# A change to a kernel

A Trainium2 kernel in raw Bass. Each change is traced through the code before it is run; then its result is given, and at the end why.

## The inputs

From the reference program:

~~~python
D_MODEL = 2048
BATCH = 1
SEQ = 256
DEPTH = 1
POOL_WINDOWS = (2, 4, 8, 16)
POOL_GROUPS = 4
POOL_GROUP_DIM = D_MODEL // 16
POOL_WIDTH = POOL_GROUPS * POOL_GROUP_DIM
GDN_HEAD_DIM = 128
GDN_HEADS = (3 * D_MODEL // 8) // GDN_HEAD_DIM
GDN_WIDTH = GDN_HEADS * GDN_HEAD_DIM
GDN_CONV = 4
GDN_CHUNK = 64
LRU_BLOCK_DIM = 128
LRU_WIDTH = D_MODEL - POOL_WIDTH - GDN_WIDTH
LRU_BLOCKS = LRU_WIDTH // LRU_BLOCK_DIM
LRU_CONV = 4
LRU_C = 8.0
IN_SIZES = (POOL_WIDTH, GDN_WIDTH, GDN_WIDTH, GDN_WIDTH, GDN_WIDTH, GDN_HEADS, GDN_HEADS, LRU_WIDTH, LRU_WIDTH)
IN_COLS = POOL_WIDTH + 4 * GDN_WIDTH + 2 * GDN_HEADS + 2 * LRU_WIDTH
D_FF = 3 * D_MODEL
FFN_CONV = 3
EPS = 1e-6
DEPTH_2 = 2
CHUNK = 64
Q_BLOCK = 128
N_BRANCH = 3
BRANCH_WIDTH = D_MODEL // 2
A_NOPE = 128
A_ROPE = 64
A_V = 128
A_HEADS = BRANCH_WIDTH // A_V
A_Q_RANK = D_MODEL // 4
A_KV_RANK = D_MODEL // 8
A_ROPE_THETA = 10000.0
B_DK = 64
B_DV = 128
B_HEADS = BRANCH_WIDTH // B_DV
B_ROT = B_DK // 4
def setup_inputs(seed=0):
    out = dict(first_inputs(seed))
    for name, value in second_inputs(seed + 1).items():
        if name != "x":
            out[name + "_2"] = value
    return out
def setup_inputs(seed=0):
    import zlib
    import numpy as np
    out = dict(_drawn_inputs(seed))
    spreads = {}
    factors = {'norm1_w': 3.225,
     'pool_b': 8.0,
     'gdn_norm_w': 5.776,
     'lru_conv_b': 2.809,
     'lru_ba': 8.0,
     'lru_bx': 8.0,
     'norm2_w': 3.378,
     'g_pre_2': 4.1,
     'a_g_cq_2': 8.0,
     'a_g_ckv_2': 8.0,
     'a_g_q_2': 8.0,
     'a_g_k_2': 8.0,
     'b_g_q_2': 8.0,
     'b_g_k_2': 8.0,
     'b_g_sub_2': 8.0,
     'c_g_q_2': 8.0,
     'c_g_k_2': 8.0,
     'c_rel_bias_2': 4.687}
    for name, (base, spread) in spreads.items():
        noise = np.random.default_rng([zlib.crc32(name.encode()), seed]).standard_normal(out[name].shape)
        drawn = base * np.exp(spread * noise) if base else spread * noise
        out[name] = jnp.asarray(drawn.astype(out[name].dtype))
    for name, factor in factors.items():
        out[name] = (out[name] * factor).astype(out[name].dtype)
    return out
~~~

## The kernel

This version passes the check below. Parts that the changes do not touch are left out, as marked.

~~~python
from contextlib import ExitStack
import concourse.bass as bass
import numpy as np
from concourse import mybir
F32 = mybir.dt.float32
F32R = mybir.dt.float32r
ALU = mybir.AluOpType
ACT = mybir.ActivationFunctionType
LN_EXP = "natural_log_exp_and_others"
GELU_TANH = "gelu_apprx_tanh_and_others"
SIGMOID = "sigmoid_and_others"
P = 128
SEQ = 256
D = 2048
KT = D // P
DFF = 3 * D
EPS = 1e-6
UNIT = KT * P
NEG = -1e30
POOL_WINDOWS = (2, 4, 8, 16)
GH = 6
GC = 64
NCHUNK = SEQ // GC
LB = 6
# ... lines 25 to 28 left out
AB_COLS = (KT - 1) * 2 * GH + P
NL = 2
NH = 8
B_GDN, B_POOL, B_LRU, B_WOUT, B_FFN = 0, 6, 7, 10, 14
# ... lines 33 to 80 left out
def build_program(nc, t, out):
    with ExitStack() as ctx:
        S = Semaphores(nc)
# ... lines 84 to 88 left out
        def at_least(eng, name, value):
            if isinstance(value, int) and value <= 0:
                return
            eng.wait_ge(S[name], value)
        raw = sb("raw", [4, UNIT])
        w_hi = sb("w_hi", [2, UNIT], F32R)
        w_lo = sb("w_lo", [2, UNIT], F32R)
# ... lines 96 to 103 left out
        rn = sb("rn", SEQ)
        tn = sb("tn", [2, 2 * SEQ])
        bank = [ctx.enter_context(nc.psum_tensor(f"bank{i}", [P, 512], F32)) for i in range(2)]
        m = [ctx.enter_context(nc.psum_tensor(f"m{i}", [P, 512], F32)) for i in range(6)]
        def load_unit(sp, n, b, src, cols=UNIT):
            at_least(sp, "lo_done", 8 * n + 2 * b - 6)
            sp.dma_start(raw[:, b, 0:cols], src).then_inc(S[f"raw_full{b}"], 16)
        def parts(cols):
            at = first_tiles(cols // P) * P
            return slice(0, at), slice(at, cols)
        def first_tiles(tiles):
            return tiles * 3 // 8
        def split_hi(act, n, b, cols=UNIT):
            at_least(act, f"raw_full{b}", 16 * n + 16)
            at_least(act, "unit_done", 4 * n + b - 1)
            for c in parts(cols):
                act.activation(w_hi[:, b % 2, c], raw[:, b, c], ACT.Copy).then_inc(S["hi_done"], 1)
        def split_hi_part(act, n, b, k, cols=UNIT):
            at_least(act, f"raw_full{b}", 16 * n + 16)
            at_least(act, "unit_done", 4 * n + b - 1)
            c = parts(cols)[k]
            act.activation(w_hi[:, b % 2, c], raw[:, b, c], ACT.Copy).then_inc(S["hi_done"], 1)
        def split_lo_part(dve, n, b, k, cols=UNIT):
            c = parts(cols)[k]
# ... lines 128 to 136 stand in the diff
        def unit(pe, n, b, act_of, outs, ready=None):
            total = sum(g[2] for g in outs)
            pe.wait_ge(S["lo_done"], 8 * n + 2 * b + 1)
            for o, t0, nt, start, stop in outs:
                for k in range(t0, t0 + nt):
                    if k == first_tiles(total):
                        pe.wait_ge(S["lo_done"], 8 * n + 2 * b + 2)
# ... lines 144 to 146 left out
                    c = slice(k * P, (k + 1) * P)
                    pe.matmul(o, w_hi[:, b % 2, c], a_hi, start=start and k == t0, stop=False)
                    pe.matmul(o, w_hi[:, b % 2, c], a_lo, start=False, stop=False)
                    last = pe.matmul(o, w_lo[:, b % 2, c], a_hi, start=False, stop=stop and k == t0 + nt - 1)
            last.then_inc(S["unit_done"], 1)
        def unit_tiles(pe, n, b, act_of, o, k0, k1, ready=None):
            for k in range(k0, k1):
                if k in (0, first_tiles(KT)):
                    pe.wait_ge(S["lo_done"], 8 * n + 2 * b + (1 if k == 0 else 2))
# ... lines 156 to 158 left out
                c = slice(k * P, (k + 1) * P)
# ... lines 160 to 164 left out
        def of(buf, base=0):
# ... lines 166 to 168 left out
        def gained_hi(act, ns, k, gain):
            act.activation(h[:, tile(k), 0:SEQ], x[:, tile(k), :], ACT.Copy, scale=gain).then_inc(S["h_hi"], 1)
        def gained_lo(dve, ns, k, gain):
            dve.wait_ge(S["h_hi"], KT * ns + k + 1)
            dve.scalar_tensor_tensor(h[:, tile(k), SEQ:2 * SEQ], x[:, tile(k), :], gain, h[:, tile(k), 0:SEQ].bitcast(F32),
                                     ALU.mult, ALU.subtract).then_inc(S["h_lo"], 1)
        def scaled(dve, dst, src):
            return dve.tensor_tensor(dst, src[:, 0:SEQ], rn[:, :], ALU.mult)
        def square_tile(act, j, k, b, gain=None):
            at_least(act, "tile_acc", (KT - 1) * j + k - 1)
            act.activation(sqx[:, b % 2, 0:SEQ].unsqueeze(1), x[:, bass.ds(k, 1), :], ACT.Square).then_inc(S["tile_sq"], 1)
            if gain is not None:
                act.activation(sqx[:, b % 2, SEQ:2 * SEQ].unsqueeze(1), x[:, bass.ds(k, 1), :], ACT.Square, scale=gain).then_inc(S["tile_sq2"], 1)
        def add_squares(pool, j, width=SEQ):
# ... lines 183 to 187 left out
            def tile(k, b):
                arrived(k)
                pool.wait_ge(S["tile_acc"], (KT - 1) * j + k)
                pool.tensor_tensor(acc, acc, sqx[:, b % 2, 0:width], ALU.add).then_inc(S["tile_acc"], 1)
            arrived(1)
            pool.tensor_tensor(acc, sqx[:, 0, 0:width], sqx[:, 1, 0:width], ALU.add).then_inc(S["tile_acc"], 2)
# ... lines 194 to 204 left out
        def factor_act(act, r, j, out):
            act.wait_ge(S["sum_mm"], j + 1)
            act.activation(out, m[0][:, 0:SEQ], ACT.Ln, bias=eps[:, 0:1], scale=1.0 / D).then_inc(S["norm_r"], 1)
            act.wait_ge(S["norm_r"], r + 1)
            act.activation(out, out, ACT.Exp, scale=-0.5).then_inc(S["norm_r"], 1)
        def normed(pe, ns):
            return lambda k: pe.wait_ge(S["h_lo"], KT * ns + k + 1)
        first_block(nc, t, ctx, S, locals())
        S.release(STREAM_SEMAPHORES)
# ... lines 214 to 221 stand in the diff
    gained_hi, gained_lo, scaled, normed, square_tile, add_squares, sum_squares, factor_act = (
        g[k] for k in ("gained_hi", "gained_lo", "scaled", "normed", "square_tile", "add_squares", "sum_squares",
                       "factor_act"))
    rn, tn, sqx = g["rn"], g["tn"], g["sqx"]
    with ExitStack() as scope:
# ... lines 227 to 232 left out
        def vec(name, k=None, n=1):
            a, cols = V1[name]
            return v1[:, a:a + cols] if k is None else v1[:, bass.ds(a + k, n)]
        ab_hi = buf("ab_hi", AB_COLS, F32R)
        ab_lo = buf("ab_lo", AB_COLS, F32R)
        sp_x = buf("sp_x", 18)
        sp_z, sp_t, sp_r, sp_e, sp = (buf(n, 18) for n in ("sp_z", "sp_t", "sp_r", "sp_e", "sp"))
        beta, gate_g, gcum, bexpg, egd = (buf(n, [2, GH]) for n in ("beta", "gate_g", "gcum", "bexpg", "egd"))
        na = buf("na", 2 * GH)
        ab_sb = buf("ab_sb", [2, 2 * GH])
# ... lines 243 to 245 left out
        sig = buf("sig", [4, SEQ])
        sq = buf("sq", [2, SEQ])
        w_ab = sq[:, :, :].rearrange("p k s -> p (k s)")[:, 0:AB_COLS]
        rs = buf("rs", [2, SEQ])
        q_t, k_t, expg, qdec = (buf(n, SEQ) for n in ("q_t", "k_t", "expg", "qdec"))
# ... lines 251 to 265 left out
        oy, zs = buf("oy", SEQ), buf("zs", SEQ)
# ... lines 267 to 280 left out
        PADW = 16
        pu = buf("pu", PADW + SEQ)
        pv = xg[:, :, :].rearrange("p k s -> p (k s)")[:, 0:2 * (PADW + SEQ)].rearrange("p (k s) -> p k s", k=2)
        pd, py = sig, pre
# ... lines 285 to 289 left out
        def _(sp_):
# ... lines 291 to 296 left out
            for b in range(1, 4):
                load_unit(sp_, 0, b, t["w1"][b, :, :])
                if b == 1:
                    sp_.dma_start(w_ab, t["w_ab"]).then_inc(S["ab_in"], 16)
            sp_.dma_start(masks[:, :], t["masks"]).then_inc(S["masks_in"], 16)
# ... lines 302 to 307 left out
        def _(pool):
# ... lines 309 to 315 left out
            pool.tensor_tensor(acc, sqx[:, 0, :], sqx[:, 1, :], ALU.add).then_inc(S["norm_add"], 2)
            for c in range(2, 8):
                pool.wait_ge(S["norm_sq"], c + 1)
                pool.wait_ge(S["norm_add"], c)
                pool.tensor_tensor(acc, acc, sqx[:, c % 2, :], ALU.add).then_inc(S["norm_add"], 1)
# ... lines 321 to 324 left out
            def silu(i, k):
                pool.wait_ge(S["silu_r"], 4 * i + k + 1)
                pool.tensor_tensor(pre[:, k, :] if k < 3 else zs[:, :], pre[:, k, :], sig[:, k, :], ALU.mult).then_inc(S["silu"], 1)
            def gate_head(j):
                pool.wait_ge(S["silu"], 4 * j + 4)
                pool.wait_ge(S["oy"], j + 1)
# ... lines 331 to 351 stand in the diff
                pool.dma_start(gw[:, :, :, :], t["gw"][i, :, :, :, :]).then_inc(S["gw_in"], 16)
            def gated_input(i):
                pool.wait_ge(S["lru_g"], i + 1)
                pool.tensor_tensor(lg[i][:, :, 1, :], lg[i][:, :, 1, :], conv_of[i][:, :, :], ALU.mult).then_inc(S["lru_b"], 1)
# ... lines 356 to 364 left out
        def _(act):
# ... lines 366 to 368 left out
            for c in range(4):
                act.wait_ge(S[f"x_in{c}"], 16)
                for k in range(4 * c, 4 * c + 4):
                    gained_hi(act, 0, k, vec("norm1", k))
                if c == 0:
                    split_hi(act, 0, 0)
# ... lines 375 to 377 left out
            def first_factor():
                act.wait_ge(S["ab_in"], 16)
                act.activation(ab_hi[:, :], w_ab, ACT.Copy).then_inc(S["ab_hi"], 1)
                act.wait_ge(S["norm_mm"], 1)
                act.activation(rn[:, :], m[0][:, 0:SEQ], ACT.Ln, bias=eps[:, 0:1], scale=1.0 / D).then_inc(S["norm_r"], 1)
                act.wait_ge(S["norm_r"], 1)
                act.activation(rn[:, :], rn[:, :], ACT.Exp, scale=-0.5).then_inc(S["norm_r"], 1)
            def sigmoid(i, b):
# ... lines 386 to 388 left out
                act.activation(sig[:, b, :], sig[:, b, :], ACT.Exp, scale=-1.0).then_inc(S["silu_r"], 1)
            def take(i, b):
                act.wait_ge(S["u_done"], 4 * i + b + 1)
                at_least(act, ("k_normed", "k_normed", "kv_tr")[b], i)
                act.activation(pre[:, b, :], sig[:, b, :], ACT.Copy,
                               scale=vec("gdn_conv", i * 12 + 4 * b + 3)).then_inc(S["tap0"], 1)
            def take_z(i):
                act.wait_ge(S["u_done"], 4 * i + 4)
                act.activation(sig[:, 3, :], pre[:, 3, :], ACT.Exp, scale=-1.0).then_inc(S["silu_e"], 1)
            def inverse_sigmoid(i, b):
                act.wait_ge(S["conv"], 9 * i + 3 * b + 3)
                act.activation(sig[:, b, :], pre[:, b, :], ACT.Exp, scale=-1.0).then_inc(S["silu_e"], 1)
            def activate(i, b):
                inverse_sigmoid(i, b)
                sigmoid(i, b)
            def squares(i):
                act.wait_ge(S["silu"], 4 * i + 2)
                act.activation(sq[:, :, :], pre[:, 0:2, :], ACT.Square).then_inc(S["qk_sq"], 1)
            def head_side(i):
                def side(k):
                    if k == 0:
                        split_hi(act, i, 1)
                        sigmoid(i - 1, 3)
                    elif k == 1:
                        take(i, 0)
                        split_hi(act, i, 2)
                        activate(i, 0)
                        take(i, 1)
                        split_hi(act, i, 3)
                    elif k == 2:
                        activate(i, 1)
                        take(i, 2)
                        split_hi(act, i + 1, 0)
                        squares(i)
                    elif k == 3:
                        inverse_sigmoid(i, 2)
                    elif k == 4:
                        sigmoid(i, 2)
                        take_z(i)
# ... lines 428 to 437 left out
            def norm_factor(j):
                act.wait_ge(S["qk_ss"], j + 1)
                act.activation(rs[:, :, :], m[0][:, :].rearrange("p (k s) -> p k s", k=2), ACT.Ln,
                               bias=eps[:, 0:1]).then_inc(S["qk_ln"], 1)
                act.wait_ge(S["qk_ln"], j + 1)
                act.activation(rs[:, :, :], rs[:, :, :], ACT.Exp, scale=-0.5).then_inc(S["qk_rs"], 1)
            def decay_rows(j):
                act.wait_ge(S["grow"], j + 1)
                act.activation(expg[:, :], m[2][:, 0:SEQ], ACT.Exp).then_inc(S["expg"], 1)
            def decay_exponentials(j):
                act.wait_ge(S["dec"], 2 * j + 2)
                act.activation(dec[:, :], dec[:, :], ACT.Exp).then_inc(S["edec"], 1)
# ... lines 450 to 453 left out
            def mix(j, side, more=True):
                side(0)
                act.wait_ge(S["kv_tr"], j + 1)
                for k, (src, col) in enumerate(((0, egd), (0, bexpg), (2, beta))):
                    for p in range(2):
                        act.activation(kcols[:, 2 * k + p, :], m[1][:, (src + p) * P:(src + p + 1) * P], ACT.Copy,
                                       scale=col[:, p, bass.ds(j, 1)]).then_inc(S["kcols"], 1)
                side(1)
# ... lines 462 to 465 left out
                side(2)
                act.wait_ge(S["o_done"], j + 1)
                act.activation(osq[:, :], m[3][:, 0:SEQ], ACT.Square).then_inc(S["osq"], 1)
                side(3)
                if more:
                    decay_rows(j + 1)
                act.wait_ge(S["oss"], j + 1)
                act.activation(ors[:, :], m[4][:, 0:SEQ], ACT.Ln, bias=eps[:, 0:1], scale=1.0 / P).then_inc(S["oln"], 1)
                act.wait_ge(S["oln"], j + 1)
                act.activation(ors[:, :], ors[:, :], ACT.Exp, scale=-0.5).then_inc(S["ors"], 1)
                if more:
                    norm_factor(j + 1)
                    decay_exponentials(j + 1)
# ... lines 479 to 510 stand in the diff
            def gate_exponentials(i):
                if i > 0:
                    act.preload_act_table_set(LN_EXP)
                if i == 1:
                    act.wait_ge(S["mix_lo"], GH + 4)
                at_least(act, "lru_h", 2 * i - 2)
                for s in range(2):
                    act.wait_ge(S["gate_mm"], 2 * i + s + 1)
                    for k in range(2):
                        act.activation(lg[i][:, s, k, :], m[s][:, k * SEQ:(k + 1) * SEQ], ACT.Exp, scale=-1.0,
                                       bias=neg_b[:, bass.ds(k * LB + 2 * i + s, 1)]).then_inc(S["lru_ge"], 1)
            def decays(i):
                act.wait_ge(S["lru_g1"], i + 1)
                act.activation(lg[i], lg[i], ACT.Ln).then_inc(S["lru_gln"], 1)
                act.wait_ge(S["lru_gln"], i + 1)
                act.activation(lg[i], lg[i], ACT.Exp, scale=-1.0).then_inc(S["lru_g"], 1)
                act.wait_ge(S["lru_scales"], 2)
                act.wait_ge(S["lru_g"], i + 1)
                at_least(act, "lru_h", 2 * i)
                for s in range(2):
                    act.activation(la[:, s, :], lg[i][:, s, 0, :], ACT.Exp,
                                   scale=decay_cols[:, 2 * i + s:2 * i + s + 1]).then_inc(S["lru_a"], 1)
            def roots(i):
                act.preload_act_table_set(GELU_TANH)
                at_least(act, "lru_bi", i)
                for s in range(2):
                    act.activation(lt[:, s, :], lg[i][:, s, 0, :], ACT.Tanh,
                                   scale=decay_cols[:, LB + 2 * i + s:LB + 2 * i + s + 1]).then_inc(S["lru_t"], 1)
# ... lines 539 to 545 left out
            def conv_tap(i, s):
# ... lines 547 to 549 left out
                act.activation(conv_of[i][:, s, :], lru_in[s], ACT.Identity, bias=vec("lru_cb", blk),
                               scale=vec("lru_conv", blk * 4 + 3)).then_inc(S["ltap0"], 1)
# ... lines 552 to 595 left out
            def ffn_third(third, last, opening=False):
                n0 = B_FFN + third * FFN_BODIES
                def up(i, first):
                    n = n0 + i
                    for s in range(2):
# ... lines 601 to 607 left out
                        act.activation(fg[:, s, :], pre[:, s, :], ACT.Copy,
                                       scale=vec("ffn_conv", 3 * pair + 2)).then_inc(S["ftap0"], 1)
# ... lines 610 to 636 left out
        def _(dve):
            dve.wait_ge(S["v1_in"], 16)
            for k in range(KT):
                gained_lo(dve, 0, k, vec("norm1", k))
                if k == 3:
                    split_lo(dve, 0, 0)
            dve.tensor_tensor(vec("pre0"), vec("pre0"), vec("final"), ALU.mult).then_inc(S["pre_gain"], 1)
            dve.tensor_scalar(neg_b[:, :], v1[:, V1["lru_ba"][0]:V1["lru_ba"][0] + 2 * LB], -1.0, None, ALU.mult).then_inc(S["neg_b"], 1)
            def take(i, b):
                dve.wait_ge(S["unit_done"], 4 * i + b + 1)
                if isinstance(i, int) and i == 0:
                    dve.wait_ge(S["norm_r"], 2)
                at_least(dve, "silu", 4 * i if b == 3 else 4 * i + b - 3)
                scaled(dve, pre[:, 3, :] if b == 3 else sig[:, b, :], bank[b % 2]).then_inc(S["u_done"], 1)
            def tap(i, b, d):
                if d == 1:
                    dve.wait_ge(S["tap0"], 3 * i + b + 1)
                else:
                    dve.wait_ge(S["conv"], 9 * i + 3 * b + d - 1)
                dve.scalar_tensor_tensor(pre[:, b, d:], sig[:, b, 0:SEQ - d], vec("gdn_conv", i * 12 + 4 * b + 3 - d),
                                         pre[:, b, d:], ALU.mult, ALU.add).then_inc(S["conv"], 1)
            def one_plus(i, b):
                dve.wait_ge(S["silu_e"], 4 * i + b + 1)
                dve.tensor_scalar(sig[:, b, :], sig[:, b, :], 1e18, 1.0, ALU.min, ALU.add).then_inc(S["silu_1p"], 1)
            def gate_columns(j, p):
                at_least(dve, "grow", j)
                dve.tensor_scalar(gb[:, p, :], ones, gate_g[:, p, bass.ds(j, 1)], None, ALU.mult).then_inc(S["gb"], 1)
                dve.tensor_scalar(gb[:, 2 + p, :], ones, beta[:, p, bass.ds(j, 1)], None, ALU.mult).then_inc(S["gb"], 1)
# ... lines 665 to 708 stand in the diff
                dve.wait_ge(S["unit_done"], 4 * B_POOL + b + 1)
                at_least(dve, "pool_d", b)
                scaled(dve, pu[:, PADW:], bank[b % 2]).then_inc(S["pool_u"], 1)
            def window_sum(b):
# ... lines 713 to 715 left out
                while at < w:
                    dst = pv[:, k % 2, :]
                    ins = dve.tensor_tensor(dst[:, PADW:], src[:, PADW:], src[:, PADW - at:PADW + SEQ - at], ALU.add)
                    ins.then_inc(S["pool_s"], 1)
                    pool_steps[0] += 1
                    dve.wait_ge(S["pool_s"], pool_steps[0])
                    src, at, k = dst, 2 * at, k + 1
                dve.tensor_tensor(pd[:, b, :], src[:, PADW:], pcnt[:, b, :], ALU.mult).then_inc(S["pool_m"], 1)
                dve.wait_ge(S["pool_m"], b + 1)
# ... lines 725 to 755 stand in the diff
                dve.scalar_tensor_tensor(q_t[:, :], pre[:, 0, :], float(P) ** -0.5, rs[:, 0, :], ALU.mult, ALU.mult).then_inc(S["q_normed"], 1)
                dve.tensor_tensor(k_t[:, :], pre[:, 1, :], rs[:, 1, :], ALU.mult).then_inc(S["k_normed"], 1)
            def turned():
                dve.transpose(tu_flat[:, 0:SEQ], tu_flat[:, SEQ:2 * SEQ]).then_inc(S["t_turned"], 1)
            def decays(j):
                dve.wait_ge(S["grow"], j + 1)
                dve.wait_ge(S["expg"], j + 1)
                for p in range(2):
                    dve.tensor_scalar(dec[:, p * P:(p + 1) * P], m[2][:, p * P:(p + 1) * P],
                                      gcum[:, p, bass.ds(j, 1)], 0.0, ALU.subtract, ALU.min).then_inc(S["dec"], 1)
            def decay_blocks(j):
                dve.wait_ge(S["edec"], j + 1)
                dec2 = dec[:, :].rearrange("p (k s) -> p k s", k=2)
                dve.tensor_tensor(dd[:, 1, :, :], dec2, upto.unsqueeze(1).broadcast_to([P, 2, P]), ALU.mult).then_inc(S["decm"], 1)
                dve.wait_ge(S["decm"], j + 1)
                dve.tensor_tensor(dd[:, 0, :, :], dd[:, 1, :, :], m[2][:, SEQ:2 * SEQ].rearrange("p (k s) -> p k s", k=2),
                                  ALU.mult).then_inc(S["decb"], 1)
            def mix(j, side, more=True):
# ... lines 774 to 783 left out
                dve.wait_ge(S["a1"], j + 1)
                dve.tensor_tensor(odd, high_blocks(ident, 1).unsqueeze(1).broadcast_to([P, 2, GC, 1]), odd,
                                  ALU.subtract).then_inc(S["u1"], 1)
                dve.wait_ge(S["u_even"], j + 1)
# ... lines 788 to 795 stand in the diff
                    b = 2 << lev
                    dve.tensor_tensor(low_blocks(xm[:, lev, :, :].rearrange("p k s -> p (k s)"), b),
                                      m[0][:, 0:P].rearrange("p (g c) -> p g c", c=b),
                                      level[lev].rearrange("p (g c) -> p g c", c=b), ALU.mult).then_inc(S["xm"], 1)
                    side("product", lev)
                    dve.wait_ge(S["ltu"], k + 1)
                    grown = high_blocks(tu_flat[:, SEQ:2 * SEQ], b)
                    dve.tensor_tensor(grown, grown, m[4][:, 0:P].rearrange("p (g c) -> p g c", c=b),
                                      ALU.subtract).then_inc(S["tu"], 1)
                    if lev < 4:
# ... lines 806 to 811 stand in the diff
                    r = slice(64 * (n % 2), 64 * (n % 2) + 64)
                    if n == 0:
                        dve.tensor_copy(vn[r, 0, :], wu[r, 1, 0, :]).then_inc(S["vn"], 1)
                    else:
# ... lines 816 to 821 stand in the diff
                        else:
                            dve.scalar_tensor_tensor(state[:, :], state[:, :], expg[:, GC * n + GC - 1:GC * n + GC],
                                                     m[5][:, 0:P], ALU.mult, ALU.add).then_inc(S["state"], 1)
                        side("state", n)
                side("chunks")
                side("sums")
                if more:
                    decays(j + 1)
                dve.wait_ge(S["ors"], j + 1)
                at_least(dve, "mix_hi", j)
                dve.scalar_tensor_tensor(oy[:, :], m[3][:, 0:SEQ], vec("gdn_norm"), ors[:, :], ALU.mult,
                                         ALU.mult).then_inc(S["oy"], 1)
                side("out")
                if more:
                    qk_normed(j + 1)
                    decay_blocks(j + 1)
                dve.wait_ge(S["mix_hi"], j + 1)
                dve.tensor_tensor(mixed[:, bass.ds(MIX_GDN + j, 1), SEQ:2 * SEQ], oy[:, :].unsqueeze(1),
                                  mixed[:, bass.ds(MIX_GDN + j, 1), 0:SEQ].bitcast(F32), ALU.subtract).then_inc(S["mix_lo"], 1)
            step = [0]
            def chain(ins):
                step[0] += 1
                ins.then_inc(S["gate_step"], 1)
                dve.wait_ge(S["gate_step"], step[0])
            def gate_logs():
                dve.wait_ge(S["ab_tok"], 1)
                chain(dve.tensor_copy(ab_sb[:, :, :].rearrange("p k c -> p (k c)"), m[1][:, 0:24]))
                chain(dve.tensor_tensor(sp_x[:, 0:12].rearrange("p (k c) -> p k c", k=2), ab_sb[:, :, 0:GH],
                                        vec("dt_bias").rearrange("p (k c) -> p k c", k=2), ALU.add))
                chain(dve.tensor_scalar(sp_x[:, 12:18], vec("lru_lam"), -1.0, None, ALU.mult))
                chain(dve.tensor_scalar(sp_r[:, :], sp_x[:, :], -1.0, None, ALU.mult))
                dve.tensor_tensor(sp_t[:, :], sp_x[:, :], sp_r[:, :], ALU.min).then_inc(S["sp_abs"], 1)
                dve.wait_ge(S["sp_e"], 1)
                chain(dve.tensor_scalar(sp_t[:, :], sp_e[:, :], 2.0, None, ALU.add))
                chain(dve.reciprocal(sp_r[:, :], sp_t[:, :]))
                chain(dve.tensor_tensor(sp_z[:, :], sp_e[:, :], sp_r[:, :], ALU.mult))
                chain(dve.tensor_tensor(sp_t[:, :], sp_z[:, :], sp_z[:, :], ALU.mult))
                chain(dve.tensor_scalar(sp_r[:, :], sp_t[:, :], 1.0 / 19, None, ALU.mult))
                for k in (17, 15, 13, 11, 9, 7, 5, 3):
                    chain(dve.scalar_tensor_tensor(sp_r[:, :], sp_r[:, :], 1.0 / k, sp_t[:, :], ALU.add, ALU.mult))
                chain(dve.scalar_tensor_tensor(sp_r[:, :], sp_r[:, :], 1.0, sp_z[:, :], ALU.add, ALU.mult))
                chain(dve.tensor_scalar(sp_r[:, :], sp_r[:, :], 2.0, None, ALU.mult))
                chain(dve.scalar_tensor_tensor(sp[:, :], sp_x[:, :], 0.0, sp_r[:, :], ALU.max, ALU.add))
                chain(dve.tensor_scalar(sp[:, 12:18], sp[:, 12:18], LRU_C, None, ALU.mult))
                dve.wait_ge(S["a_exp"], 1)
                flat = gate_g[:, :, :].rearrange("p k c -> p (k c)")
# ... lines 868 to 914 stand in the diff
            def pooled(b):
                dve.wait_ge(S["pool_mm"], b + 1)
                dve.tensor_scalar(py[:, b, :], m[b % 2][:, 0:SEQ], vec("pool_b", b), vec("pool_scale", b), ALU.add,
                                  ALU.mult).then_inc(S["pool_y"], 1)
            def pooled_lo(b):
                dve.wait_ge(S["mix_hi"], GH + b + 1)
                dve.tensor_tensor(mixed[:, MIX_POOL + b, SEQ:2 * SEQ], py[:, b, :], mixed[:, MIX_POOL + b, 0:SEQ].bitcast(F32),
                                  ALU.subtract).then_inc(S["mix_lo"], 1)
# ... lines 923 to 926 left out
            def conv(i, s):
                blk = 2 * i + s
                dve.wait_ge(S["ltap0"], blk + 1)
                for d in (1, 2, 3):
                    if d > 1:
                        dve.wait_ge(S["lconv"], 3 * blk + d - 1)
                    dve.scalar_tensor_tensor(conv_of[i][:, s, d:], lru_in[s][:, 0:SEQ - d], vec("lru_conv", blk * 4 + 3 - d),
                                             conv_of[i][:, s, d:], ALU.mult, ALU.add).then_inc(S["lconv"], 1)
# ... lines 935 to 938 left out
            def gates(i):
                dve.wait_ge(S["lru_ge"], 4 * i + 4)
                lg_f = lg[i].rearrange("p a k s -> p (a k s)")
                dve.tensor_scalar(lg_f, lg_f, 1e18, 1.0, ALU.min, ALU.add).then_inc(S["lru_g1"], 1)
            def multipliers(i):
                dve.wait_ge(S["lru_m"], i + 1)
                fl = "p k s -> p (k s)"
                dve.scalar_tensor_tensor(lt[:, :, :].rearrange(fl), la.rearrange(fl), 1.0, lt[:, :, :].rearrange(fl),
                                         ALU.add, ALU.mult).then_inc(S["lru_m2"], 1)
# ... lines 948 to 953 left out
            def recur(i):
                dve.wait_ge(S["lru_bi"], i + 1)
                at_least(dve, "mix_lo", GH + 4 + i)
                for s in range(2):
                    dve.tensor_tensor_scan(lh[:, s, :], la[:, s, :], lg[i][:, s, 1, :], 0.0, ALU.mult, ALU.add).then_inc(S["lru_h"], 1)
# ... lines 959 to 961 left out
            def recur_lo(i):
                dve.wait_ge(S["mix_hi"], GH + 4 + i + 1)
# ... lines 964 to 1304 left out
BR_A, BR_B, BR_C = 0, 1, 2
# ... lines 1306 to 1326 left out
def hybrid_layers(nc, t, out, ctx, S, g):
    sb, at_least, first_tiles = g["sb"], g["at_least"], g["first_tiles"]
    load_unit, split_hi, split_lo, split_lo_part, unit, unit_tiles, of = (
        g[k] for k in ("load_unit", "split_hi", "split_lo", "split_lo_part", "unit", "unit_tiles", "of"))
    x, h, ident, ones, ones64, eps, shared = (g[k] for k in ("x", "h", "ident", "ones", "ones64", "eps", "shared"))
    bank, m, sqx, tn, rn, mid = (g[k] for k in ("bank", "m", "sqx", "tn", "rn", "mixed"))
    w_hi, w_lo, first_tiles = (g[k] for k in ("w_hi", "w_lo", "first_tiles"))
# ... lines 1334 to 1336 left out
    with ExitStack() as scope:
# ... lines 1338 to 1348 left out
        sig = buf("sig2", [2, SEQ])
# ... lines 1350 to 1366 left out
        oy = buf("oy2", SEQ)
# ... lines 1368 to 1370 left out
        def vec(l, name, n=None):
            a, cols = V2[name]
            return v2[:, bass.ds(l * V2_COLS + V2_AT + a, n or cols)]
# ... lines 1374 to 1566 left out
        def _(act):
# ... lines 1568 to 1582 left out
            def squares(T, k, src, dst):
                act.wait_ge(S["h_ss"], T)
                act.activation(dst[:, k, :], src, ACT.Square).then_inc(S["h_sq"], 1)
            def norm(br, T, B=None):
# ... lines 1587 to 1590 left out
                act.activation(rs, m[0 if br == BR_A else 2][:, :].rearrange("p (k s) -> p k s", k=2), ACT.Ln, bias=eps[:, 0:1],
                               scale=1.0 / (64 if br == BR_B else P)).then_inc(S["h_ln"], 1)
# ... lines 1593 to 1690 left out
            def values(l, br, two, n, T):
# ... lines 1692 to 1694 left out
                for tok in range(2):
                    act.activation(v_tok[:, :, tok * P:(tok + 1) * P],
                                   m[tok][:, 0:SEQ].rearrange("p (e s) -> p e s", e=2), ACT.Copy,
                                   scale=rn_t[:, 2 * tok:2 * tok + 1]).then_inc(S["v_half"], 1)
# ... lines 1699 to 1802 left out
        def _(dve):
# ... lines 1804 to 1834 left out
            def maxima(br, T, B):
                dve.wait_ge(S["p_tr"], T)
                for c in range(2 if br == BR_B else 1):
# ... lines 1838 to 1843 left out
                    for k, (a, b) in enumerate(((0, P), (P, 3 * P))):
                        ins = dve.tensor_tensor_reduce(sc[:, c, a:b], m[3 + c][:, a:b], msk[:, a:b], 1.0, -3.0e38, ALU.add,
# ... lines 1846 to 2102 left out
        def _(pe):
# ... lines 2104 to 2145 left out
            def product(T, ready, at, e, o):
# ... lines 2147 to 2341 left out
    at = np.cumsum([0, 512, 768, 768, 768, 768, 6, 6, 768, 768])
# ... lines 2343 to 2430 left out
~~~

## The check

Each version is built for the chip and then run in the instruction-level simulator with its race detector on. The run must end, and the outputs must be finite and agree with the reference within bounds. A version can fail by a data race, a semaphore race, a deadlock, NaN or inf, wrong values, a read of memory that it has not written, or a refusal by the build. The simulator fills memory that was never written with NaN and refuses most reads of bytes that still belong to an earlier tile.

## Change 1, to the kernel above

~~~diff
--- before.py
+++ after.py
@@ -128,9 +128,12 @@
             dve.wait_ge(S["hi_done"], 8 * n + 2 * b + k + 1)
             dve.tensor_tensor(w_lo[:, b % 2, c], raw[:, b, c], w_hi[:, b % 2, c].bitcast(F32),
                               ALU.subtract).then_inc(S["lo_done"], 1)
-        def split_lo_turn(eng, n, b, k):
-            at_least(eng, "lo_done", 8 * n + 2 * b + k)
-            split_lo_part(eng, n, b, k)
+        def split_lo_third(dve, n, b, k):
+            c = slice((0, 6, 11)[k] * P, (6, 11, KT)[k] * P)
+            dve.wait_ge(S["hi_done"], 8 * n + 2 * b + (1, 2, 2)[k])
+            ins = dve.tensor_tensor(w_lo[:, b % 2, c], raw[:, b, c], w_hi[:, b % 2, c].bitcast(F32), ALU.subtract)
+            if k != 1:
+                ins.then_inc(S["lo_done"], 1)
         def split_lo(dve, n, b, cols=UNIT):
             for k in range(2):
                 split_lo_part(dve, n, b, k, cols)
@@ -214,8 +217,8 @@
         hybrid_layers(nc, t, out, ctx, S, locals())
 def first_block(nc, t, ctx, S, g):
     sb, at_least, first_tiles = g["sb"], g["at_least"], g["first_tiles"]
-    load_unit, split_hi, split_hi_part, split_lo, split_lo_part, split_lo_turn, unit, unit_tiles, of = (
-        g[k] for k in ("load_unit", "split_hi", "split_hi_part", "split_lo", "split_lo_part", "split_lo_turn", "unit",
+    load_unit, split_hi, split_hi_part, split_lo, split_lo_part, split_lo_third, unit, unit_tiles, of = (
+        g[k] for k in ("load_unit", "split_hi", "split_hi_part", "split_lo", "split_lo_part", "split_lo_third", "unit",
                        "unit_tiles", "of"))
     x, h, ident, ones, eps = (g[k] for k in ("x", "h", "ident", "ones", "eps"))
     bank, m, shared, mixed = g["bank"], g["m"], g["shared"], g["mixed"]
@@ -331,21 +334,14 @@
                 pool.tensor_tensor(oy[:, :], oy[:, :], zs[:, :], ALU.mult).then_inc(S["oz"], 1)
             for k in range(3):
                 silu(0, k)
-            split_lo_turn(pool, 1, 1, 1)
             silu(0, 3)
             with pool.Fori(1, GH) as i:
-                split_lo_turn(pool, i, 2, 1)
                 silu(i, 0)
-                split_lo_turn(pool, i, 3, 1)
                 silu(i, 1)
-                split_lo_turn(pool, i + 1, 0, 1)
                 gate_head(i - 1)
                 silu(i, 2)
-                split_lo_turn(pool, i + 1, 1, 1)
                 pool.wait_ge(S["oz"], i)
                 silu(i, 3)
-            split_lo_turn(pool, B_POOL, 2, 1)
-            split_lo_turn(pool, B_POOL, 3, 1)
             gate_head(GH - 1)
             def gate_weights(i):
                 at_least(pool, "gate_mm", 2 * i)
@@ -479,32 +475,33 @@
                 act.wait_ge(S["oz"], j + 1)
                 act.activation(mixed[:, bass.ds(MIX_GDN + j, 1), 0:SEQ], oy[:, :].unsqueeze(1), ACT.Copy).then_inc(S["mix_hi"], 1)
                 side(4)
-            for b in range(3):
-                if b < 2:
-                    split_hi(act, 0, b + 1)
-                if b == 0:
-                    first_factor()
-                take(0, b)
-                activate(0, b)
-                if b == 1:
-                    split_hi(act, 0, 3)
-                    act.wait_ge(S["sp_abs"], 1)
-                    act.activation(sp_e[:, :], sp_t[:, :], ACT.Exp).then_inc(S["sp_e"], 1)
-                    act.activation(beta[:, :, :], ab_sb[:, :, GH:2 * GH],
-                                   ACT.Exp, scale=-1.0).then_inc(S["beta_e"], 1)
-                    act.activation(na[:, :], vec("a_log"), ACT.Exp).then_inc(S["a_exp"], 1)
-                    squares(0)
-                    split_hi(act, 1, 0)
+            split_hi(act, 0, 1)
+            first_factor()
+            take(0, 0)
+            activate(0, 0)
+            split_hi(act, 0, 2)
+            take(0, 1)
+            activate(0, 1)
+            split_hi(act, 0, 3)
+            act.wait_ge(S["sp_abs"], 1)
+            act.activation(sp_e[:, :], sp_t[:, :], ACT.Exp).then_inc(S["sp_e"], 1)
+            act.activation(beta[:, :, :], ab_sb[:, :, GH:2 * GH],
+                           ACT.Exp, scale=-1.0).then_inc(S["beta_e"], 1)
+            act.activation(na[:, :], vec("a_log"), ACT.Exp).then_inc(S["a_exp"], 1)
+            squares(0)
+            split_hi(act, 1, 0)
             act.wait_ge(S["const_in"], 16)
             unit_columns()
-            decay_rows(0)
-            norm_factor(0)
-            take_z(0)
             act.wait_ge(S["sums_sb"], 1)
             act.activation(bexpg[:, :, :], sums[:, 0:12].rearrange("p (k c) -> p k c", k=2), ACT.Exp).then_inc(S["exp_gc"], 1)
             act.wait_ge(S["gd"], 1)
             act.activation(egd[:, :, :], egd[:, :, :], ACT.Exp).then_inc(S["egd"], 1)
+            take(0, 2)
+            decay_rows(0)
+            norm_factor(0)
             decay_exponentials(0)
+            activate(0, 2)
+            take_z(0)
             with act.Fori(1, GH) as i:
                 mix(i - 1, head_side(i))
             mix(GH - 1, pool_side, False)
@@ -665,44 +662,56 @@
             def head_side(i):
                 def side(at, k=0):
                     if at == "inverse":
-                        split_lo_turn(dve, i, 1, 0)
-                        one_plus(i - 1, 3)
+                        split_lo_third(dve, i, 1, 0)
+                        split_lo_third(dve, i, 1, 1)
                     elif (at, k) == ("product", 0):
+                        split_lo_third(dve, i, 1, 2)
                         take(i, 0)
                     elif (at, k) == ("turned", 0):
+                        one_plus(i - 1, 3)
                         tap(i, 0, 1)
                     elif (at, k) == ("product", 1):
                         tap(i, 0, 2)
+                        tap(i, 0, 3)
                     elif (at, k) == ("turned", 1):
-                        split_lo_turn(dve, i, 2, 0)
+                        split_lo_third(dve, i, 2, 0)
+                        one_plus(i, 0)
                     elif (at, k) == ("product", 2):
-                        tap(i, 0, 3)
+                        split_lo_third(dve, i, 2, 1)
                     elif (at, k) == ("turned", 2):
-                        one_plus(i, 0)
                         take(i, 1)
+                        split_lo_third(dve, i, 2, 2)
+                    elif (at, k) == ("product", 3):
+                        tap(i, 1, 1)
+                        tap(i, 1, 2)
                     elif (at, k) == ("turned", 3):
-                        tap(i, 1, 1)
+                        tap(i, 1, 3)
                     elif (at, k) == ("product", 4):
-                        tap(i, 1, 2)
+                        gate_columns(i, 0)
                     elif at == "solved":
-                        split_lo_turn(dve, i, 3, 0)
-                        tap(i, 1, 3)
+                        split_lo_third(dve, i, 3, 0)
+                        split_lo_third(dve, i, 3, 1)
+                    elif (at, k) == ("values", 0):
+                        split_lo_third(dve, i, 3, 2)
                     elif (at, k) == ("state", 0):
                         one_plus(i, 1)
-                        gate_columns(i, 0)
+                        gate_columns(i, 1)
+                    elif (at, k) == ("values", 1):
+                        take(i, 2)
                     elif (at, k) == ("state", 1):
-                        take(i, 2)
-                        gate_columns(i, 1)
+                        tap(i, 2, 1)
+                    elif (at, k) == ("values", 2):
+                        tap(i, 2, 2)
                     elif (at, k) == ("state", 2):
-                        tap(i, 2, 1)
+                        tap(i, 2, 3)
                     elif at == "chunks":
-                        tap(i, 2, 2)
-                        tap(i, 2, 3)
-                        split_lo_turn(dve, i + 1, 0, 0)
+                        split_lo_third(dve, i + 1, 0, 0)
                     elif at == "sums":
                         one_plus(i, 2)
+                        split_lo_third(dve, i + 1, 0, 1)
                     elif at == "out":
                         take(i, 3)
+                        split_lo_third(dve, i + 1, 0, 2)
                 return side
             pool_steps = [0]
             def take_pool(b):
@@ -725,31 +734,42 @@
                 dve.tensor_tensor(pd[:, b, :], pd[:, b, :], pu[:, PADW:], ALU.subtract).then_inc(S["pool_d"], 1)
             def pool_side(at, k=0):
                 if at == "inverse":
-                    split_lo_turn(dve, B_POOL, 1, 0)
-                    one_plus(GH - 1, 3)
+                    split_lo_third(dve, B_POOL, 1, 0)
+                    split_lo_third(dve, B_POOL, 1, 1)
                     dve.wait_ge(S["pads"], 2)
                     dve.wait_ge(S["pool_c_in"], 16)
                 elif (at, k) == ("product", 0):
+                    split_lo_third(dve, B_POOL, 1, 2)
                     take_pool(0)
+                elif (at, k) == ("turned", 0):
+                    one_plus(GH - 1, 3)
                 elif (at, k) == ("turned", 1):
-                    split_lo_turn(dve, B_POOL, 2, 0)
+                    split_lo_third(dve, B_POOL, 2, 0)
                 elif (at, k) == ("product", 2):
+                    split_lo_third(dve, B_POOL, 2, 1)
+                elif (at, k) == ("turned", 2):
+                    split_lo_third(dve, B_POOL, 2, 2)
+                elif (at, k) == ("product", 3):
                     window_sum(0)
-                elif (at, k) == ("turned", 2):
+                elif (at, k) == ("turned", 3):
                     take_pool(1)
                 elif at == "solved":
-                    split_lo_turn(dve, B_POOL, 3, 0)
+                    split_lo_third(dve, B_POOL, 3, 0)
+                    split_lo_third(dve, B_POOL, 3, 1)
+                elif (at, k) == ("values", 0):
+                    split_lo_third(dve, B_POOL, 3, 2)
                 elif (at, k) == ("state", 0):
                     window_sum(1)
                 elif (at, k) == ("state", 1):
                     take_pool(2)
                 elif at == "chunks":
-                    split_lo_turn(dve, B_POOL + 1, 0, 0)
+                    split_lo_part(dve, B_POOL + 1, 0, 0)
                     split_lo_part(dve, B_POOL + 1, 0, 1)
                 elif at == "sums":
                     window_sum(2)
                 elif at == "out":
                     take_pool(3)
+                    dve.wait_ge(S["silu"], 4 * GH)
                     window_sum(3)
             def qk_normed(j):
                 dve.wait_ge(S["qk_rs"], j + 1)
@@ -788,8 +808,6 @@
                 dve.wait_ge(S["u1"], j + 1)
                 turned()
                 side("inverse")
-                dve.wait_ge(S["expg"], j + 1)
-                dve.tensor_tensor(qdec[:, :], q_t[:, :], expg[:, :], ALU.mult).then_inc(S["qdec"], 1)
                 for lev in range(5):
                     k = 5 * j + lev
                     dve.wait_ge(S["lx"], k + 1)
@@ -806,6 +824,8 @@
                         dve.wait_ge(S["tu"], k + 1)
                         turned()
                         side("turned", lev)
+                dve.wait_ge(S["expg"], j + 1)
+                dve.tensor_tensor(qdec[:, :], q_t[:, :], expg[:, :], ALU.mult).then_inc(S["qdec"], 1)
                 side("solved")
                 dve.wait_ge(S["wu_sb"], j + 1)
                 for n in range(4):
@@ -816,6 +836,7 @@
                         dve.wait_ge(S["ws"], 3 * j + n)
                         dve.tensor_tensor(vn[r, n % 2, :], wu[r, 1, n // 2, :], m[2][r, 0:P], ALU.subtract).then_inc(S["vn"], 1)
                     if n < 3:
+                        side("values", n)
                         dve.wait_ge(S["ds"], 3 * j + n + 1)
                         if n == 0:
                             dve.tensor_copy(state[:, :], m[5][:, 0:P]).then_inc(S["state"], 1)
@@ -868,47 +889,54 @@
                 dve.scalar_tensor_tensor(flat, sp[:, 0:12], -1.0, na[:, :], ALU.mult, ALU.mult).then_inc(S["gate_g"], 1)
                 dve.tensor_scalar(decay_cols[:, 0:LB], sp[:, 12:18], -1.0, None, ALU.mult).then_inc(S["lru_scales"], 1)
                 dve.tensor_scalar(decay_cols[:, LB:2 * LB], sp[:, 12:18], 0.5, None, ALU.mult).then_inc(S["lru_scales"], 1)
-            for b in range(3):
-                if b < 2:
-                    split_lo(dve, 0, b + 1)
-                if b == 0:
-                    dve.wait_ge(S["ab_hi"], 1)
-                    dve.tensor_tensor(ab_lo[:, :], w_ab, ab_hi[:, :].bitcast(F32), ALU.subtract).then_inc(S["ab_lo"], 1)
-                take(0, b)
+            def taps(b):
                 for d in (1, 2, 3):
                     tap(0, b, d)
                 one_plus(0, b)
-                if b == 1:
-                    dve.wait_ge(S["ab_mm"], 1)
-                    dve.tensor_tensor(oy[0:2 * GH, :], m[1][0:2 * GH, 0:SEQ], rn[0:2 * GH, :], ALU.mult).then_inc(S["ab_rows"], 1)
-                    split_lo(dve, 0, 3)
-                    gate_logs()
-                    dve.wait_ge(S["beta_e"], 1)
-                    bflat = beta[:, :, :].rearrange("p k c -> p (k c)")
-                    chain(dve.tensor_scalar(bflat, bflat, 1.0, None, ALU.add))
-                    chain(dve.reciprocal(bflat, bflat))
-                    dve.wait_ge(S["gate_g"], 1)
-                    gate_columns(0, 0)
-                    gate_columns(0, 1)
-                    split_lo_part(dve, 1, 0, 0)
-            split_lo_part(dve, 1, 0, 1)
-            take(0, 3)
+            split_lo(dve, 0, 1)
+            dve.wait_ge(S["ab_hi"], 1)
+            dve.tensor_tensor(ab_lo[:, :], w_ab, ab_hi[:, :].bitcast(F32), ALU.subtract).then_inc(S["ab_lo"], 1)
+            take(0, 0)
+            taps(0)
+            split_lo(dve, 0, 2)
+            take(0, 1)
+            taps(1)
+            dve.wait_ge(S["ab_mm"], 1)
+            dve.tensor_tensor(oy[0:2 * GH, :], m[1][0:2 * GH, 0:SEQ], rn[0:2 * GH, :], ALU.mult).then_inc(S["ab_rows"], 1)
+            split_lo(dve, 0, 3)
+            gate_logs()
+            dve.wait_ge(S["beta_e"], 1)
+            bflat = beta[:, :, :].rearrange("p k c -> p (k c)")
+            chain(dve.tensor_scalar(bflat, bflat, 1.0, None, ALU.add))
+            chain(dve.reciprocal(bflat, bflat))
+            dve.wait_ge(S["gate_g"], 1)
+            gate_columns(0, 0)
+            gate_columns(0, 1)
+            split_lo_third(dve, 1, 0, 0)
             dve.wait_ge(S["gate_sums"], 1)
             dve.tensor_copy(sums[:, :], m[1][:, 32:60]).then_inc(S["sums_sb"], 1)
             dve.wait_ge(S["sums_sb"], 1)
             chain(dve.tensor_copy(gcum[:, :, :].rearrange("p k c -> p (k c)"), sums[:, 0:12]))
             dve.tensor_tensor(egd[:, :, :].rearrange("p k c -> p (k c)"), sums[:, 16:28],
                               gcum[:, :, :].rearrange("p k c -> p (k c)"), ALU.subtract).then_inc(S["gd"], 1)
+            take(0, 2)
+            split_lo_third(dve, 1, 0, 1)
+            decays(0)
+            split_lo_third(dve, 1, 0, 2)
+            tap(0, 2, 1)
+            dve.wait_ge(S["masks_in"], 16)
+            qk_normed(0)
+            decay_blocks(0)
+            tap(0, 2, 2)
+            tap(0, 2, 3)
+            one_plus(0, 2)
+            take(0, 3)
             dve.wait_ge(S["exp_gc"], 1)
             bex = bexpg[:, :, :].rearrange("p k c -> p (k c)")
             dve.tensor_tensor(bex, bex, bflat, ALU.mult).then_inc(S["bexpg"], 1)
-            dve.wait_ge(S["masks_in"], 16)
             dve.wait_ge(S["xm_zero"], 1)
             dve.wait_ge(S["bexpg"], 1)
             dve.wait_ge(S["egd"], 1)
-            decays(0)
-            qk_normed(0)
-            decay_blocks(0)
             with dve.Fori(1, GH) as i:
                 mix(i - 1, head_side(i))
             mix(GH - 1, pool_side, False)
~~~

### Trace

1. The hunks in order.
- Helper: `split_lo_turn` becomes `split_lo_third`, with tiles 0:6, 6:11 and 11:16, `hi_done` offsets (1,2,2), and no `lo_done` increment for k=1.
- The name lists follow the rename.
- Pool: all `split_lo_turn` calls go, with their `lo_done` and `hi_done` waits.
- ACT prologue: unrolled. The `bexpg` and `egd` exponentials move ahead of `take(0, 2)`. `activate(0, 2)` and `take_z(0)` move behind `decay_exponentials(0)`.
- DVE `head_side`: reordered, with a new hook "values". `one_plus(i - 1, 3)` moves to ("turned", 0).
- DVE `pool_side`: the same, plus a new wait `silu` ≥ 4·GH.
- DVE `mix`: `qdec` moves behind the level loop, and `side("values", n)` is added.
- DVE prologue: `decays`, `qk_normed` and `decay_blocks` move ahead of `tap(0, 2, 2)`. `take(0, 3)` moves later.

2. The helper. UNIT = 2048 and `first_tiles(16)` = 48//8 = 6, so third 0 equals `parts` 0 (columns 0:768). Thirds 1 and 2 cover 768:2048, written by the second `hi_done`, and both wait for offset 2. Each unit still gets two increments: for n=1, b=1 these are 11 and 12, which `unit` awaits as 8n+2b+1 and 8n+2b+2.
Does the uncounted third finish before PE reads tiles 6 to 10, or before `load_unit` refills `raw`? The Trainium skill, "PSUM — Partial Sum Buffer", calls the VectorE queue strict FIFO and says engine-attached updates fire on completion. It does not say outright that DVE completions keep that order. This is a residual risk. The operands are those of `split_lo_part`, on the same engine.

3. `lo_done` order. The DVE is now the only incrementer, so the `at_least(eng, "lo_done", …)` turn wait has no second party. Prologue order: (0,0), (0,1), (0,2), (0,3), (1,0) reach 10. Trip i=1 runs (1,1), (1,2), (1,3), (2,0) and reaches 18. Trip 5 ends on (6,0) at 50. `pool_side` runs (6,1) to (6,3) and (7,0), reaching 58. The counts ascend without a gap. The overwrite of `w_lo[:, b % 2]` follows `hi_done`, and `split_hi` waits `unit_done` ≥ 4n+b−1 first.

4. Prologue liveness. ACT `sums_sb` ≥ 1 needs the DVE copy, which follows `gate_sums` and `split_lo_third(dve, 1, 0, 0)`. That split needs `hi_done` 9 from `split_hi(act, 1, 0)`, earlier on ACT, which waits `unit_done` ≥ 3. Unit (0,2) needs `lo_done` 6, already given.
The rest alternates cleanly: DVE `take(0, 2)` (u_done 3) → ACT `take(0, 2)` (tap0 3), `decay_rows(0)` → DVE `decays(0)` → `tap(0, 2, 1)` → `qk_normed(0)` (ACT `norm_factor`) → `decay_blocks(0)` (ACT `decay_exponentials`) → conv 9 → ACT `inverse_sigmoid` → `one_plus(0, 2)` → `sigmoid(0, 2)`.
The PE program is left out, so whether `gate_sums`, `grow` and `qk_ss` come before unit (0,3) and (1,0) cannot be read. Should unit (1,0) come first, it needs `lo_done` 10, which now follows `decays(0)` and its `grow` wait. It also writes `bank[0]`, formerly freed by `take(0, 2)` before `lo_done` 10. That order still holds for 10. For 9, both versions issue the first part ahead of `take(0, 2)`, so the guard there lies in unseen lines.

5. Shared memory in the prologue. Moved `sums` copy reads `m[1][:, 32:60]` under `gate_sums`, and the previous DVE reader of `m[1]` is chained. ACT reads `sums` after `sums_sb` and `egd` after `gd`. `decays(0)` reads `gcum`, written under `chain`. It reads `m[2]` after `expg` ≥ 1, so ACT's read of that bank has ended. `dec` and `dd` are written while `pre[:, 2]` and `sig[:, 2]` are live; their definitions are left out, so aliasing cannot be tested. `masks_in` still precedes `decay_blocks(0)`. `take(0, 3)` writes `pre[:, 3]` first, and `take_z(0)` waits `u_done` ≥ 4.

6. Loop liveness, trip i=1 (j=0). ACT side(0) runs `split_hi(act, 1, 1)` and then `sigmoid(0, 3)`, which follows `one_plus(0, 3)`, now at ("turned", 0). Behind it ACT does `kcols` and side(1). The DVE reaches that point through `lx` and `ltu` of level 0, `hi_done` 12 and `unit_done` 5. None of the printed waits needs `kcols`; a PE wait on `kcols` before level 0 would close a cycle, and those lines are left out.
DVE `take(1, 0)` waits `silu` ≥ 1 only. ACT side(1) then pairs as follows: `take(1, 0)` gives tap0 4 for `tap(1, 0, 1)`; `split_hi(1, 2)` feeds ("turned", 1); `activate(1, 0)` needs conv 12, given at ("product", 1), then `one_plus(1, 0)`; `take(1, 1)` feeds ("product", 3); `split_hi(1, 3)` needs `unit_done` 6 and feeds "solved". `conv`, `silu_1p` and `u_done` keep their b order, also for i=3 and i=5.
Side(2): `activate(1, 1)` needs `one_plus` at ("state", 0). `take(1, 2)` at ("values", 1) waits `unit_done` 7, one hook earlier than before; its `lo_done` 14 came at ("turned", 2). Third 2 of (i+1, 0) arrives at "out", after `take(i, 3)`, which needs unit (i,3) only.

7. Pool without its split waits. Does a remaining pool access lose an order? `silu(i, k)` waits `silu_r`, which follows `silu_e`, `conv` and the take chain. `silu(i, 3)` writes `zs` after `oz` ≥ i. `gate_head(j)` waits `silu` ≥ 4j+4 and `oy`. Each access keeps its own wait.

8. `pd` is `sig`. `window_sum(0)` writes `sig[:, 0]`, last read by `silu(5, 0)`; `qk_normed(5)` came through `squares(5)` with `silu` ≥ 22, which covers b=0 and b=1. `window_sum(3)` writes `sig[:, 3]`, read by `silu(5, 3)`, the 24th increment, closed by the new wait on 24.
`window_sum(2)` writes `sig[:, 2]`, read by `silu(5, 2)`, the 23rd. The DVE waited `wu_sb` and `kv_tr` products of head 5, and the transposes of `pre[:, 2]` need that `silu`, as `take`'s wait on `kv_tr` for b=2 indicates. The line itself is in the unseen PE program.

9. `gate_columns(i, 0)` at ("product", 4) waits `grow` ≥ i before rewriting `gb`, with p=0 before p=1 as before. `qdec` now follows level 4; its readers wait the `qdec` count, and `expg` is rewritten only after `o_done`. PE's use of `qdec` before `ltu` of level 4 would hang, and is not visible. `q_t` is rewritten at `qk_normed(j + 1)`, after `ors`, downstream of `qdec`.

10. Weighing. No printed line yields a certain fault. The possible ones rank: a cycle through the unseen PE order, then a race report on the uncounted third, then aliasing in the prologue. The riskiest new access is PE's read of `w_lo` tiles 6 to 10, closed by third 2's `lo_done` increment later on the same FIFO queue. The riskiest write, `sig[:, 3]`, is closed by `dve.wait_ge(S["silu"], 4 * GH)`. The forecast is a pass, with moderate confidence.

Verdict before the run: it passes the check (chance of passing: 60 in 100).

### Result

The version passed the check. It also gave the right result on a Trainium2 chip.

## Why change 1 passed

A near version failed with a data race:

~~~text
RaceCondition: Single-core race (core 0)
WRITE(sig) without proper synchronization with prior op READ(sig) which is Pool instruction #48, but this WRITE is only synchronized with Pool instructions through #47.
Prior Instruction I-190 :  PL TensorTensor wait:S[silu_r]>=R[Pool_tmp_187] out=[dt.float32@zs_set:[[256, 128], [1, 256]]] in=[dt.float32@pre_set+768:[[1024, 128], [1, 256]], dt.float32@sig_set+768:[[1024, 128], [1, 256]]] op=AluOpType.mult  update:S[silu]++1
[cut]
~~~

From that version to this one:

~~~diff
--- before.py
+++ after.py
@@ -770,4 +770,5 @@
                 elif at == "out":
                     take_pool(3)
+                    dve.wait_ge(S["silu"], 4 * GH)
                     window_sum(3)
             def qk_normed(j):
~~~

`pd, py = sig, pre` makes the pooling output an alias of `sig`. So `window_sum(3)` on VectorE writes `sig[:, 3]`, which Pool's last `silu(i, 3)` (i = 5) reads. The near version's message names that read: Pool TensorTensor I-190, waiting on `silu_r`, output `zs`, inputs `pre_set+768` and `sig_set+768` (768 = 3·256), updating `silu`. The writer is cut from the message; by the diff it is likely the first `pd[:, b, :]` write at b = 3.

The rule comes from the Trainium skill, "Trainium Architecture — The Big Picture": engines are ordered only by semaphores, so an overwrite needs a wait that covers the other engine's read, directly or through later increments. `silu` counts 4 in the prologue and 4 in each of 5 trips, so this read is increment 24 = 4·GH. `dve.wait_ge(S["silu"], 4 * GH)` awaits exactly that.

Before the change, Pool ran `split_lo_turn(pool, B_POOL, 2, 1)` and `(pool, B_POOL, 3, 1)` after that `silu`. Their `lo_done` increments reached VectorE through `split_lo_turn`'s turn wait and through `unit_done` ≥ 28 in `take_pool(3)`. Removing Pool's splits cut both paths. The message says the write was synchronised through #47, one short of #48, so `silu(5, 2)` was already covered. Without the wait a late Pool read could multiply pooled values into `zs` on a chip (not run).

The trace in hindsight. Step 8 decided it: it found the `pd`/`sig` alias and the wait on 24. Step 7 looked only at Pool's own waits and missed that the removed splits had ordered VectorE behind Pool.

Step 6 is false in "`take(1, 0)` waits `silu` ≥ 1 only": it also waits `unit_done` ≥ 5. It is also false in saying that `take(i, 3)` "needs unit (i,3) only": it also waits `silu` ≥ 4i.

Steps 4, 5, 6, 8 and 9 rested on left-out PE or buffer lines. The pass rules out a cycle and a reported race there; the message's #47 supports the `sig[:, 2]` guess. Step 2's uncounted third raised no report, and the version gave the right result on a chip, though that does not prove the order.

To carry over. When work and its semaphore increments move off one engine, check which writes on other engines were ordered behind that engine's earlier reads through those increments. Aliased buffers such as `pd = sig` at a phase boundary need this check most.
